# A change to a kernel

A Trainium2 kernel in Tile. Each change is traced through the code before it is run; then its result is given, and at the end why.

## The inputs

From the reference program:

~~~python
D_MODEL = 1024
BATCH = 1
SEQ = 512
DEPTH = 1
N_BRANCH = 4
BRANCH_W = D_MODEL // N_BRANCH
N_GROUPS = 4
GROUP_W = BRANCH_W // N_GROUPS
SHORTCONV_K = 3
GLA_CHUNK = 64
GLA_RANK = 16
GLA_TAU = 16.0
SGU_CHUNK = 128
LRU_CONV_K = 4
LRU_C = 8.0
N_MEM = 256
XA_HEADS = 4
XA_HEAD_DIM = D_MODEL // XA_HEADS
D_FF = ((8 * D_MODEL // 3 + 127) // 128) * 128
FFN_CONV_K = 3
N_NORMS = 7
EPS = 1e-6
IN_WIDTHS = (BRANCH_W, BRANCH_W, BRANCH_W,
             BRANCH_W, BRANCH_W, BRANCH_W, BRANCH_W, GLA_RANK,
             BRANCH_W, BRANCH_W,
             BRANCH_W, BRANCH_W)
D_IN = sum(IN_WIDTHS)
SPLIT_POINTS = tuple(int(v) for v in np.cumsum(IN_WIDTHS)[:-1])
kernel_name = 'hybrid_gated_parallel_mixer_trunk'
_drawn_inputs = setup_inputs
def setup_inputs(seed: int = 0) -> dict:
    key = jax.random.key(seed)
    ks = iter(jax.random.split(key, 40))
    L, D, W, G, C = DEPTH, D_MODEL, BRANCH_W, N_GROUPS, GROUP_W
    def nrm(shape, scale):
        return jax.random.normal(next(ks), shape, jnp.float32) * scale
    def gain(shape):
        return 1.0 + nrm(shape, 0.05)
    a8 = jax.random.uniform(next(ks), (L, W), jnp.float32, 0.9, 0.999)
    a_base = a8 ** (1.0 / LRU_C)
    lru_lambda = jnp.log(a_base) - jnp.log1p(-a_base)
    return {
        'x': nrm((BATCH, SEQ, D), 1.0),
        'mem': nrm((BATCH, N_MEM, D), 1.0),
        'norm_g': gain((L, N_NORMS, D)),
        'w_in': nrm((L, D, D_IN), D ** -0.5),
        'sc_conv_w': nrm((L, SHORTCONV_K, W), SHORTCONV_K ** -0.5),
        'gla_w_alpha': nrm((L, GLA_RANK, W), GLA_RANK ** -0.5),
        'gla_b_alpha': nrm((L, W), 0.5),
        'gla_norm_g': gain((L, W)),
        'sgu_ln_g': gain((L, W)),
        'sgu_ln_b': nrm((L, W), 0.02),
        'sgu_w': nrm((L, G, SGU_CHUNK, SGU_CHUNK), SGU_CHUNK ** -0.5),
        'sgu_b': 1.0 + nrm((L, G, SGU_CHUNK), 0.1),
        'lru_conv_w': nrm((L, LRU_CONV_K, W), LRU_CONV_K ** -0.5),
        'lru_conv_b': nrm((L, W), 0.02),
        'lru_w_a': nrm((L, G, C, C), C ** -0.5),
        'lru_b_a': nrm((L, W), 0.1),
        'lru_w_x': nrm((L, G, C, C), C ** -0.5),
        'lru_b_x': nrm((L, W), 0.1),
        'lru_lambda': lru_lambda,
        'w_gate': nrm((L, D, N_BRANCH * D), D ** -0.5),
        'b_gate': nrm((L, N_BRANCH, D), 0.1),
        'w_branch': nrm((L, N_BRANCH, W, D), W ** -0.5),
        'w_mix_out': nrm((L, D, D), D ** -0.5),
        'xa_wq': nrm((L, D, D), D ** -0.5),
        'xa_wkv': nrm((L, D, 2 * D), D ** -0.5),
        'xa_wo': nrm((L, D, D), D ** -0.5),
        'ffn_w_up': nrm((L, D, 2 * D_FF), D ** -0.5),
        'ffn_conv_w': nrm((L, FFN_CONV_K, 2 * D_FF), FFN_CONV_K ** -0.5),
        'ffn_conv_b': nrm((L, 2 * D_FF), 0.02),
        'ffn_w_down': nrm((L, D_FF, D), D_FF ** -0.5),
    }
def setup_inputs(seed=0):
    import zlib
    import numpy as np
    out = dict(_drawn_inputs(seed))
    spreads = {}
    factors = {'gla_norm_g': 4.345,
     'sgu_ln_g': 3.545,
     'sgu_ln_b': 8.0,
     'lru_b_a': 8.0,
     'lru_b_x': 8.0,
     'ffn_conv_b': 4.104}
    for name, (base, spread) in spreads.items():
        noise = np.random.default_rng([zlib.crc32(name.encode()), seed]).standard_normal(out[name].shape)
        drawn = base * np.exp(spread * noise) if base else spread * noise
        out[name] = __import__('jax').numpy.asarray(drawn.astype(out[name].dtype))
    for name, factor in factors.items():
        out[name] = (out[name] * factor).astype(out[name].dtype)
    return out
~~~

## The kernel

This version passes the check below. Parts that the changes do not touch are left out, as marked.

~~~python
from contextlib import ExitStack, nullcontext
import concourse.bass as bass
import concourse.tile as tile
from concourse import mybir
from concourse.masks import make_identity
from concourse._compat import with_exitstack
F32 = mybir.dt.float32
F32R = mybir.dt.float32r
I32 = mybir.dt.int32
AF = mybir.ActivationFunctionType
ALU = mybir.AluOpType
AX = mybir.AxisListType
PSUM = bass.MemoryType.PSUM
P = 128
S = 512
D = 1024
KT = D // P
FF = 2816
NF = FF // P
NMEM = 256
EPS = 1e-6
NSLOT = 70
LOOK = 2
_PAR = {}
_off = 0
for _n, _w in (("norm", 7 * KT), ("scw", 6), ("balpha", 2), ("glang", 2), ("lcw", 8), ("lcb", 2),
               ("lba", 2), ("lbx", 2), ("bgate", 32), ("fcw", 3 * 2 * NF), ("fcb", 2 * NF)):
    _PAR[_n] = _off
    _off += _w
NPAR = _off
@with_exitstack
def tile_trunk(ctx: ExitStack, tc: tile.TileContext, a: dict, out: bass.AP):
    nc = tc.nc
    cp = ctx.enter_context(tc.tile_pool(name="cp", bufs=1))
    sp = ctx.enter_context(tc.tile_pool(name="sp", bufs=1))
    wp = ctx.enter_context(tc.tile_pool(name="wp", bufs=1))
    tp = ctx.enter_context(tc.tile_pool(name="tp", bufs=2))
    pp = ctx.enter_context(tc.tile_pool(name="pp", bufs=1, space=PSUM))
    scalar, vector, gpsimd, tensor, sync = nc.scalar, nc.vector, nc.gpsimd, nc.tensor, nc.sync
    free = list(range(NSLOT))
    held = {}
    serial = [0]
    def get(name, dt=F32):
        i = free.pop(0)
        serial[0] += 1
        t = sp.tile([P, S], dt, tag=f"s{i}", name=f"{name}_{serial[0]}")
        held[id(t)] = (i, t)
        return t
    def put(*ts):
        for t in ts:
            free.append(held.pop(id(t))[0])
    def bank(tag, name):
        serial[0] += 1
        return pp.tile([P, S], F32, tag=tag, bufs={"A": 2, "B": 4, "C": 2}[tag], name=f"{name}_{serial[0]}")
    def load_unit(ap, n):
        serial[0] += 1
        raw = wp.tile([P, 1024], F32, tag="raw", bufs=4, name=f"raw_{serial[0]}")
        hi = wp.tile([P, 1024], F32R, tag="whi", bufs=4, name=f"whi_{serial[0]}")
        lo = wp.tile([P, 1024], F32R, tag="wlo", bufs=4, name=f"wlo_{serial[0]}")
        sync.dma_start(raw[:, :n], ap)
        scalar.copy(hi[:, :n], raw[:, :n])
        vector.tensor_tensor(lo[:, :n], raw[:, :n], hi[:, :n].bitcast(F32), op=ALU.subtract)
        return lambda c0, c1: (hi[:, c0:c1], lo[:, c0:c1])
    js = (0, NF, 1, NF + 1)
    order = (2, 3, 0, 1)
    plan = [(a["w_in"][i], 1024) for i in range(18)]
    for kb in order:
        for m in range(KT):
            plan += [(a["w_br"][kb * 2 + m // 4], 1024)] if m % 4 == 0 else []
            plan += [(a["w_gate"][kb * KT + m], 1024)]
    for nm in ("w_mix", "w_k", "w_v", "w_q"):
        plan += [(a[nm][m], 1024) for m in range(KT)]
    plan += [(a["w_o"][m], 1024) for m in range(4)]
    plan += [(a["w_up"][j], 1024) for j in js[:3]]
    for f in range(2, NF):
        plan += [(a["w_up"][f], 1024), (a["w_up"][NF + f], 1024)]
    NP = NF // 2
    for c in (0, 1, 1):
        plan += [(a["w_down"][c * NP + i], 1024) for i in range(NP)]
    loaded, taken = [], [0]
    def prefetch(n):
        while len(loaded) < min(taken[0] + n, len(plan)):
            loaded.append(load_unit(*plan[len(loaded)]))
    def unit(ahead=LOOK):
        prefetch(1 + ahead)
        taken[0] += 1
        return loaded[taken[0] - 1]
    def unit_kept(ap, n=1024):
        serial[0] += 1
        raw = wp.tile([P, 1024], F32, tag="raw", bufs=4, name=f"raw_{serial[0]}")
        sync.dma_start(raw[:, :n], ap)
        ts = []
        for c in range(0, n, S):
            e = min(S, n - c)
            hi, lo = get("kwh", F32R), get("kwl", F32R)
            scalar.copy(hi[:, :e], raw[:, c:c + e])
            vector.tensor_tensor(lo[:, :e], raw[:, c:c + e], hi[:, :e].bitcast(F32), op=ALU.subtract)
            ts.append((hi, lo))
        def cols(c0, c1):
            hi, lo = ts[c0 // S]
            return hi[:, c0 % S:c0 % S + c1 - c0], lo[:, c0 % S:c0 % S + c1 - c0]
        return cols, [t for p in ts for t in p]
    def mm3(ps, w, x, first, last):
        tensor.matmul(ps, lhsT=w[0], rhs=x[0], start=first, stop=False)
        tensor.matmul(ps, lhsT=w[0], rhs=x[1], start=False, stop=False)
        tensor.matmul(ps, lhsT=w[1], rhs=x[0], start=False, stop=last)
    fibers = []
    def pump():
        if fibers:
            try:
                next(fibers[0])
            except StopIteration:
                fibers.pop(0)
    def drain():
        while fibers:
            pump()
    def dense(ps, wu, xs, width=P, base=0, first=True, last=True, tok=None):
        tok = slice(0, xs[0][0].shape[1]) if tok is None else tok
        n = len(xs)
        for k, (xh, xl) in enumerate(xs):
            c = base + k * width
            mm3(ps, wu(c, c + width), (xh[:, tok], xl[:, tok]), first and k == 0, last and k == n - 1)
            pump()
    def split(src, name, free_src=False):
        hi, lo = get(name + "h", F32R), get(name + "l", F32R)
        scalar.copy(hi, src)
        vector.tensor_tensor(lo, src, hi.bitcast(F32), op=ALU.subtract)
        if free_src:
            put(src)
        return hi, lo
    par = cp.tile([P, NPAR], F32, name="par")
    def pc(name, i):
        o = _PAR[name] + i
        return par[:, o:o + 1]
    def gcol(n, k):
        return pc("norm", n * KT + k)
    ident = cp.tile([P, P], F32, name="ident")
    make_identity(nc, ident)
    ones = cp.tile([P, 1], F32, name="ones")
    gpsimd.memset(ones, 1.0)
    epsc = cp.tile([P, 1], F32, name="epsc")
    gpsimd.memset(epsc, EPS)
    warm = tp.tile([P, 1], F32, tag="warm", bufs=1, name="warm")
    scalar.activation(warm, ones, AF.Sqrt)
    halfones = cp.tile([P, 2], F32, name="halfones")
    gpsimd.memset(halfones, 0.0)
    gpsimd.memset(halfones[0:64, 0:1], 1.0)
    gpsimd.memset(halfones[64:128, 1:2], 1.0)
    def rstd_tok(parts, name, red=None, width=D, t0=0, t1=4):
        red = ones if red is None else red
        w = red.shape[1]
        ps = bank("C", "sumtok")
        for t in range(t0, t1):
            for j, sq in enumerate(parts):
                tensor.matmul(ps[:, t * w:(t + 1) * w], lhsT=sq[:, t * P:(t + 1) * P], rhs=red,
                              start=j == 0, stop=j == len(parts) - 1)
        return rstd_of(ps, slice(t0 * w, t1 * w), name, width)
    def rstd_of(src, c, name, width=D):
        serial[0] += 1
        rs = tp.tile([P, 8], F32, tag="rs", bufs=4, name=f"{name}_{serial[0]}")
        scalar.activation(rs[:, c], src[:, c], AF.Sqrt, bias=epsc, scale=1.0 / width)
        vector.reciprocal(rs[:, c], rs[:, c])
        return rs
    class RowNorm:
        def __init__(self, src, n, name):
            self.src, self.n, self.name, self.todo = src, n, name, [(t, c) for t in range(n) for c in range(2)]
            self.parts = tp.tile([P, 2, 4], F32, tag="parts", bufs=2, name=f"{name}_parts")
        def step(self, count):
            for _ in range(count):
                t, c = self.todo.pop(0)
                row = get("row")
                sync.dma_start(row, self.src[t][:, c * S:(c + 1) * S])
                scalar.activation(row, row, AF.Square, accum_out=self.parts[:, c, t:t + 1])
                put(row)
        def rstd(self):
            self.step(len(self.todo))
            vector.tensor_add(self.parts[:, 0, 0:self.n], self.parts[:, 0, 0:self.n], self.parts[:, 1, 0:self.n])
            return rstd_of(self.parts[:, 0, :], slice(0, self.n), self.name)
    def bcast_tok(rs, w=1, t0=0, t1=4):
        ps = bank("C", "bctok")
        for t in range(t0, t1):
            for j in range(w):
                r = P // w
                tensor.matmul(ps[j * r:(j + 1) * r, t * P:(t + 1) * P],
                              lhsT=rs[:, t * w + j:t * w + j + 1].to_broadcast([P, r]), rhs=ident,
                              start=True, stop=True)
        return ps
    x = [get(f"x{k}") for k in range(KT)]
    VA = 256 + 16
    vps = [bank("B", f"va{t}") for t in range(4)]
    sps = [bank("A", f"sv{t}") for t in range(2)]
    gn0 = cp.tile([P, KT], F32, name="gn0")
# ... lines 193 to 195 left out
    def rows(ps, k, wpair, tiles):
        for i, (xi, wi) in enumerate(((0, 0), (1, 0), (0, 1))):
            for bk, t in zip(ps, tiles):
                tensor.matmul(bk[:, 0:wpair[wi].shape[1]], lhsT=xg[k][xi][:, t * P:(t + 1) * P], rhs=wpair[wi],
                              start=k == 0 and i == 0, stop=k == KT - 1 and i == 2)
    for k in range(KT):
        sync.dma_start(x[k], a["xT"][k])
        raw = wp.tile([P, 1024], F32, tag="raw", bufs=4, name=f"rawv{k}")
# ... lines 204 to 210 left out
        hi, lo = get("xgh", F32R), get("xgl", F32R)
        scalar.activation(hi, x[k], AF.Copy, scale=gn0[:, k:k + 1])
        wh = wp.tile([P, 1024], F32R, tag="whi", bufs=4, name=f"whv{k}")
        wl = wp.tile([P, 1024], F32R, tag="wlo", bufs=4, name=f"wlv{k}")
# ... lines 215 to 224 left out
        sh, sl = svw[-1][0][:, c], svw[-1][1][:, c]
# ... lines 226 to 238 left out
    altok = tp.tile([P, 64], F32, tag="altok", bufs=1, name="altok")
# ... lines 240 to 249 left out
        ps = bank("A", f"sv{t}")
# ... lines 251 to 263 left out
    def vtok(t, c0, c1):
        return vt[t // 2][:, (t % 2) * 256 + c0:(t % 2) * 256 + c1]
# ... lines 266 to 283 left out
    walpha = cp.tile([16, 256], F32, name="walpha")
# ... lines 285 to 288 left out
    causal = cp.tile([P, P], F32, name="causal")
# ... lines 290 to 296 left out
    R2 = range(2)
    def w_in(tag="A"):
        ps = bank(tag, "win")
        dense(ps, unit(), xg)
        return ps
    def normed(ps, name):
        t = get(name)
        vector.tensor_tensor(t, ps, rb0s, op=ALU.mult)
        return t
    mixed = []
    def sgu_fiber():
        vn = []
        for t in range(4):
# ... lines 310 to 314 left out
            st6 = tp.tile([P, 6], F32, tag="st6", name=f"st6_{t}")
            vector.bn_stats(st6, sv)
            mv = tp.tile([P, 2], F32, tag="mv", name=f"mv_{t}")
            vector.bn_aggr(mv, st6)
            sd = tp.tile([P, 1], F32, tag="sd", name=f"sd_{t}")
# ... lines 320 to 326 left out
        for _ in range(3):
# ... lines 328 to 348 left out
    gl_dl = [tp.tile([P, 8], F32, tag="dl", name=f"dl{p}") for p in R2]
    gl_r = []
    def decay_fiber():
# ... lines 352 to 358 left out
        ee = wp.tile([P, 1024], F32, tag="raw", bufs=4, name="ee")
# ... lines 360 to 362 left out
        scalar.activation(ee, ee, AF.Exp, scale=-1.0)
        scalar.activation(ee, ee, AF.Ln, bias=1.0)
# ... lines 365 to 377 left out
    def gla_fiber(p):
# ... lines 379 to 398 left out
        ss = [get("ss") for _ in R2]
        for t in ss:
            gpsimd.memset(t, 0.0)
        for _ in range(3):
# ... lines 403 to 413 left out
                def at(m):
                    return ss[m // 4][f, (m % 4) * P + hh * 64:(m % 4) * P + hh * 64 + 64]
# ... lines 416 to 429 left out
        for _ in range(6):
# ... lines 431 to 438 left out
        ps = bank("C", "hsum")
        for t in range(4):
            tensor.matmul(ps[:, 2 * t:2 * t + 2], lhsT=sq[:, t * P:(t + 1) * P], rhs=halfones, start=True, stop=True)
        rs = tp.tile([P, 8], F32, tag="rsg", name=f"rsg{p}")
# ... lines 443 to 449 left out
        for t in range(4):
            tt = slice(t * P, (t + 1) * P)
            tensor.matmul(rb[:, tt], lhsT=rw[:, tt], rhs=ident, start=True, stop=True)
        yield
        scalar.copy(sq, rb)
        vector.scalar_tensor_tensor(sq, o_ps, pc("glang", p), sq, op0=ALU.mult, op1=ALU.mult)
        put(*st, ktt, *ss, rw, gl_q[p], gl_k[p], gl_kte[p])
        while len(gl_r) <= p:
            yield
        vector.tensor_mul(sq, sq, gl_r[p])
        put(gl_r[p])
        y[1][p] = split(sq, "yb", True)
    lam = cp.tile([P, 2], F32, name="lam")
    la = [tp.tile([P, 2], F32, tag=f"la{i}", bufs=1, name=f"la{i}") for i in range(5)]
    pos8, neg8 = la[3], la[4]
    def lru_rate():
        sync.dma_start(lam, a["lam"])
        scalar.activation(la[0], lam, AF.Abs)
        scalar.activation(la[0], la[0], AF.Exp, scale=-1.0)
        vector.tensor_scalar(la[1], la[0], 2.0, None, op0=ALU.add)
        vector.reciprocal(la[1], la[1])
        vector.tensor_mul(la[0], la[0], la[1])
        vector.tensor_mul(la[1], la[0], la[0])
        vector.tensor_scalar(la[2], la[1], 1.0 / 17.0, 1.0 / 15.0, op0=ALU.mult, op1=ALU.add)
        for c in (13.0, 11.0, 9.0, 7.0, 5.0, 3.0, 1.0):
            vector.tensor_mul(la[2], la[2], la[1])
            vector.tensor_scalar(la[2], la[2], 1.0 / c, None, op0=ALU.add)
        vector.tensor_mul(la[2], la[2], la[0])
        vector.tensor_scalar(la[1], lam, -1.0, 0.0, op0=ALU.mult, op1=ALU.max)
        vector.scalar_tensor_tensor(la[1], la[2], 2.0, la[1], op0=ALU.mult, op1=ALU.add)
        vector.tensor_scalar(pos8, la[1], 8.0, None, op0=ALU.mult)
        vector.tensor_scalar(neg8, la[1], -8.0, None, op0=ALU.mult)
    def conv(dst, src, taps, wname, stride, off, bias):
        scalar.activation(dst, src, AF.Identity, bias=bias, scale=pc(wname, (taps - 1) * stride + off))
        for s in range(1, taps):
            vector.scalar_tensor_tensor(dst[:, s:S], src[:, 0:S - s], pc(wname, (taps - 1 - s) * stride + off),
                                        dst[:, s:S], op0=ALU.mult, op1=ALU.add)
    lru_h, lru_g = [None] * 2, []
    def lru_fiber(p, rx):
        xc = get("xc")
        conv(xc, rx, 4, "lcw", 2, p, pc("lcb", p))
        yield
        gr, gi = bank("C", "gr"), bank("C", "gi")
        for i, ps in enumerate((gr, gi)):
            for t in R2:
                tt = slice(t * 256, (t + 1) * 256)
                tensor.matmul(ps[:, tt], lhsT=lruw[:, i * 256 + p * P:i * 256 + (p + 1) * P], rhs=xc[:, tt],
                              start=True, stop=True)
        yield
        rr, ii = rx, get("ii")
        scalar.activation(rr, gr, AF.Sigmoid, bias=pc("lba", p))
        scalar.activation(ii, gi, AF.Sigmoid, bias=pc("lbx", p))
        vector.tensor_mul(xc, xc, ii)
        av = get("av")
        scalar.activation(av, rr, AF.Exp, scale=neg8[:, p:p + 1])
        scalar.activation(rr, rr, AF.Tanh, scale=pos8[:, p:p + 1])
        vector.tensor_mul(ii, av, av)
        vector.scalar_tensor_tensor(ii, ii, 1.0, rr, op0=ALU.add, op1=ALU.mult)
        scalar.activation(ii, ii, AF.Sqrt)
        vector.tensor_mul(xc, xc, ii)
        vector.tensor_tensor_scan(rr, av, xc, 0.0, op0=ALU.mult, op1=ALU.add)
        put(xc, ii, av)
        while len(lru_g) <= p:
# ... lines 513 to 515 left out
        put(rr)
        y[3][p] = split(gg, "yd", True)
    fibers += [decay_fiber(), sgu_fiber()]
    for p in R2:
# ... lines 520 to 526 left out
        ps = w_in("B")
        vector.scalar_tensor_tensor(gl_q[p], ps, 0.125, gl_q[p], op0=ALU.mult, op1=ALU.mult)
    for p in R2:
        rx = normed(w_in(), "rx")
        fibers.append(lru_fiber(p, rx))
        if p == 0:
            fibers.append(gla_fiber(0))
    fibers.append(gla_fiber(1))
    for p in R2:
        ps = w_in()
        vector.tensor_tensor(mixed[p], ps, mixed[p], op=ALU.mult)
        y[2][p] = split(mixed[p], "yc", True)
    for p in R2:
        gg = normed(w_in(), "gg")
        scalar.activation(gg, gg, AF.Gelu_apprx_tanh)
        lru_g.append(gg)
    sc = [normed(w_in(), "ac") for _ in R2]
    for p in R2:
        vector.tensor_mul(sc[p], sc[p], rb0s)
        ps = w_in()
        vector.tensor_tensor(sc[p], ps, sc[p], op=ALU.mult)
        cv = get("cv")
        conv(cv, sc[p], 3, "scw", 2, p, 0.0)
        vector.tensor_mul(cv, cv, rb0s)
        put(sc[p])
        sc[p] = cv
    for p in R2:
        ps = w_in()
        vector.tensor_tensor(sc[p], ps, sc[p], op=ALU.mult)
        y[0][p] = split(sc[p], "ya", True)
    for p in R2:
        r = normed(w_in(), "r")
        sg = get("sg")
        scalar.activation(sg, r, AF.Sigmoid)
        vector.tensor_mul(sg, sg, r)
        put(r)
        gl_r.append(sg)
    acc = [None] * KT
    merged = []
    for ki, kb in enumerate(order):
        for m in range(KT):
            if m % 4 == 0:
                wb = unit()
            wg = unit()
            gp = bank("A", "gate")
            dense(gp, wg, xg)
            if kb == 1:
                drain()
            bp = bank("C", "br")
            dense(bp, wb, y[kb], base=(m % 4) * 256)
            sg = normed(gp, "sg")
            scalar.activation(sg, sg, AF.Sigmoid, bias=pc("bgate", kb * KT + m))
            vector.tensor_tensor(sg, bp, sg, op=ALU.mult)
            if ki == 0:
                acc[m] = sg
            else:
                vector.tensor_add(acc[m], acc[m], sg)
                put(sg)
                if ki == 3:
                    merged.append(split(acc[m], "mg", True))
        for p in range(2):
            put(*y[kb][p])
    for t in xg:
        put(*t)
    put(rb0s, lruw, *vt)
    mm = [get("mem") for _ in range(4)]
    for j in range(4):
        sync.dma_start(mm[j], a["memT"][j])
    rsm = RowNorm(a["mem_rows"], 2, "rsm").rstd()
    rbm = bcast_tok(rsm, t1=2)
    mem = []
    for j in range(4):
        for i in range(2):
            c = slice(i * 256, (i + 1) * 256)
            vector.scalar_tensor_tensor(mm[j][:, c], mm[j][:, c], gcol(4, 2 * j + i), rbm[:, 0:256],
                                        op0=ALU.mult, op1=ALU.mult)
        mem.append(split(mm[j], "mem", True))
    memk = [(mem[k // 2][0][:, (k % 2) * 256:(k % 2 + 1) * 256],
             mem[k // 2][1][:, (k % 2) * 256:(k % 2 + 1) * 256]) for k in range(KT)]
    LO, HI = slice(0, 256), slice(256, S)
    HALF = (slice(0, S), slice(S, D))
    T4 = range(4)
    def gains(n):
        g2 = [get("gain") for _ in range(2)]
        for c in range(2):
            sync.dma_start(g2[c], a["g_rows"][n, HALF[c]].partition_broadcast(P))
        return g2
    class TokNorm:
        def __init__(self, name):
            self.ss = tp.tile([P, 8], F32, tag="tss", bufs=6, name=f"ss_{name}")
            self.rs = tp.tile([P, 4], F32, tag="trs", bufs=6, name=f"rs_{name}")
        def square(self, src, t, c):
            sq = get("sq")
            scalar.activation(sq, src, AF.Square, accum_out=self.ss[:, c * 4 + t:c * 4 + t + 1])
            put(sq)
        def add(self, t0, t1):
            vector.tensor_add(self.rs[:, t0:t1], self.ss[:, t0:t1], self.ss[:, 4 + t0:4 + t1])
        def root(self, t0, t1):
            r = self.rs[:, t0:t1]
            scalar.activation(r, r, AF.Sqrt, bias=epsc, scale=1.0 / D)
            vector.reciprocal(r, r)
        def col(self, t):
            return self.rs[:, t:t + 1]
    def tok_unit(ps, xs, ts, kp, wu):
        n = len(xs)
        for t in ts:
            tt = slice(t * P, (t + 1) * P)
            for i in range(2):
                k = 2 * kp + i
                mm3(ps[t], (xs[k][0][:, tt], xs[k][1][:, tt]), wu(i * S, (i + 1) * S), k == 0, k == n - 1)
    xt = [[get("xt") for _ in range(2)] for _ in T4]
    for t in T4:
        for c in range(2):
            sync.dma_start(xt[t][c], a["x_rows"][t][:, HALF[c]])
    g1 = gains(1)
    n1, n2 = TokNorm("n1"), TokNorm("n2")
    yt = [[None, None] for _ in T4]
    for c in range(2):
        ps = [bank("B" if c == 0 else "AACC"[t], "mo") for t in T4]
        for kp in range(4):
            tok_unit(ps, merged, T4, kp, unit())
        for t in T4:
            n1.square(ps[t], t, c)
            yt[t][c] = get("yt")
            vector.tensor_tensor(yt[t][c], ps[t], g1[c], op=ALU.mult)
            if t == 0:
                scalar.activation(warm, n1.ss[:, c * 4:c * 4 + 1], AF.Sqrt, scale=0.0, bias=epsc)
    for t in merged:
        put(*t)
    put(*g1)
    n1.add(0, 4)
    n1.root(0, 4)
    for c in range(2):
        for t in T4:
            vector.scalar_tensor_tensor(xt[t][c], yt[t][c], n1.col(t), xt[t][c], op0=ALU.mult, op1=ALU.add)
            put(yt[t][c])
            n2.square(xt[t][c], t, c)
    n2.add(0, 4)
    n2.root(0, 4)
    qs = cp.tile([P, 8], F32, name="qs")
    vector.tensor_scalar(qs[:, 0:4], n2.rs, 1.0 / 16.0, None, op0=ALU.mult)
    vector.tensor_scalar(qs[:, 4:8], n2.rs, -1.0 / 16.0, None, op0=ALU.mult)
    h2 = []
    def turn2(ks, tags):
        pss = []
        for k, tag in zip(ks, tags):
            ps = bank(tag, "h2T")
            for t in T4:
                tensor.transpose(ps[:, t * P:(t + 1) * P], xt[t][k // 4][:, (k % 4) * P:(k % 4 + 1) * P], ident)
            pss.append(ps)
        for k, ps in zip(ks, pss):
            hi, lo = get("h2h", F32R), get("h2l", F32R)
            scalar.activation(hi, ps, AF.Copy, scale=gcol(2, k))
            vector.scalar_tensor_tensor(lo, ps, gcol(2, k), hi.bitcast(F32), op0=ALU.mult, op1=ALU.subtract)
            h2.append((hi, lo))
    kk = [(get("kh", F32R), get("kl", F32R)) for _ in range(4)]
    for m in range(KT):
        ps = bank("A", "kT")
        dense(ps[:, 0:256], unit(), memk)
        c = slice((m % 2) * 256, (m % 2 + 1) * 256)
        hi, lo = kk[m // 2]
        scalar.copy(hi[:, c], ps[:, 0:256])
        vector.tensor_tensor(lo[:, c], ps[:, 0:256], hi[:, c].bitcast(F32), op=ALU.subtract)
        if m == 6:
            turn2(range(4), "BBBB")
    vv = [[None] * 2 for _ in range(2)]
    for cb in range(2):
        ps = [bank("B", "v") for _ in range(2)]
        for kp in range(4):
            wu = unit()
            for t in range(2):
                for i in range(2):
                    k = 2 * kp + i
                    tt = slice(t * P, (t + 1) * P)
                    mm3(ps[t], (memk[k][0][:, tt], memk[k][1][:, tt]), wu(i * S, (i + 1) * S),
                        k == 0, k == KT - 1)
        for t in range(2):
            vv[t][cb] = split(ps[t], "v")
        if cb == 0:
            turn2(range(4, 8), "AACC")
    for t in mem:
        put(*t)
    def wq(hd):
        q = []
        for i in range(2):
            ps = bank("A", "q")
            dense(ps, unit(), h2)
            q.append(split(ps, "q"))
            if hd == 0 and i == 0:
                scalar.activation(warm, ps[:, 0:1], AF.Exp, scale=0.0)
        return q
    def scores(hd, q):
        serial[0] += 1
        pr = tp.tile([P, 1024], F32, tag="pr", bufs=3, name=f"p_{serial[0]}")
        mx = tp.tile([P, 8], F32, tag="mx", bufs=4, name=f"mx_{serial[0]}")
        for t2 in range(2):
            ps = bank("C", "sc")
            for i in range(2):
                t = 2 * t2 + i
                tt = slice(t * P, (t + 1) * P)
                for d in range(2):
                    c = slice(d * 256, (d + 1) * 256)
                    mm3(ps[:, i * 256:(i + 1) * 256], (q[d][0][:, tt], q[d][1][:, tt]),
                        (kk[hd][0][:, c], kk[hd][1][:, c]), d == 0, d == 1)
            m2 = slice(2 * t2, 2 * t2 + 2)
            vector.reduce_max(mx[:, m2], ps.rearrange("p (t m) -> p t m", t=2), axis=AX.X)
            vector.tensor_mul(mx[:, m2], mx[:, m2], qs[:, 4 + 2 * t2:6 + 2 * t2])
            for i in range(2):
                t = 2 * t2 + i
                scalar.activation(pr[:, t * 256:(t + 1) * 256], ps[:, i * 256:(i + 1) * 256], AF.Exp,
                                  bias=mx[:, t:t + 1], scale=qs[:, t:t + 1], accum_out=mx[:, 4 + t:5 + t])
        vector.reciprocal(mx[:, 4:8], mx[:, 4:8])
        p3 = pr.rearrange("p (t m) -> p t m", t=4)
        vector.tensor_tensor(p3, p3, mx[:, 4:8].unsqueeze(2).to_broadcast([P, 4, 256]), op=ALU.mult)
        for d in range(2):
            put(*q[d])
        return pr
    def pv(hd, pr):
        pt = []
        banks = [bank("B", "pT") for _ in range(2)]
        for mt, ps in enumerate(banks):
            for t in range(4):
                tensor.transpose(ps[:, t * P:(t + 1) * P], pr[:, t * 256 + mt * P:t * 256 + (mt + 1) * P], ident)
        for ps in banks:
            pt.append(split(ps, "pt"))
        o = []
        for d in range(2):
            ps = bank("B", "oT")
            c0 = (hd % 2) * 256 + d * P
            for mt in range(2):
                vh, vl = vv[mt][hd // 2]
                mm3(ps, (vh[:, c0:c0 + P], vl[:, c0:c0 + P]), pt[mt], mt == 0, mt == 1)
            o.append(split(ps, "o"))
        for t in pt:
            put(*t)
        return o
    o = []
    qh, ph = {0: wq(0)}, {}
    def attend(hd):
        ph[hd] = scores(hd, qh.pop(hd))
        put(*kk[hd])
    for hd in range(4):
        if hd < 3:
            qh[hd + 1] = wq(hd + 1)
            if hd == 2:
                for t in h2:
                    put(*t)
        if hd < 2:
            attend(hd)
            if hd == 1:
                o += pv(0, ph.pop(0))
        elif hd == 2:
            attend(2)
            o += pv(1, ph.pop(1))
            attend(3)
    o += pv(2, ph.pop(2))
    o += pv(3, ph.pop(3))
    for t in range(2):
        for cb in range(2):
            put(*vv[t][cb])
    g3 = gains(3)
    n3, n4 = TokNorm("n3"), TokNorm("n4")
    ps = [bank("AACC"[t], "wo") for t in T4]
    for kp in range(4):
        tok_unit(ps, o, T4, kp, unit())
    kept = [unit_kept(a["w_o"][4 + kp]) for kp in range(4)]
    upw = [unit(0) for _ in js[:3]]
    upk = unit_kept(a["w_up"][js[3]])
    upw.append(upk[0])
    def wo_post(ps, t, c):
        n3.square(ps, t, c)
        if c == 1:
            n3.add(t, t + 1)
        yt[t][c] = get("yt")
        vector.tensor_tensor(yt[t][c], ps, g3[c], op=ALU.mult)
    for t in T4:
        wo_post(ps[t], t, 0)
        if t == 0:
            scalar.activation(warm, n3.ss[:, 0:1], AF.Sqrt, scale=0.0, bias=epsc)
    h3 = [(get("h3h", F32R), get("h3l", F32R)) for _ in range(KT)]
    hn = [[None, None] for _ in T4]
    def wo_tile(t, ps, kps):
        for kp in kps:
            tok_unit({t: ps}, o, (t,), kp, kept[kp][0])
    def residual2(t, ps):
        with tc.high_priority() if t != 2 else nullcontext():
            wo_post(ps, t, 1)
            n3.root(t, t + 1)
            for c in range(2):
                vector.scalar_tensor_tensor(xt[t][c], yt[t][c], n3.col(t), xt[t][c], op0=ALU.mult, op1=ALU.add)
                put(yt[t][c])
                n4.square(xt[t][c], t, c)
            n4.add(t, t + 1)
            n4.root(t, t + 1)
            for c in range(2):
                hn[t][c] = get("hn")
                scalar.activation(hn[t][c], xt[t][c], AF.Copy, scale=n4.col(t))
    def turn3(t0):
        tok = slice(t0 * P, (t0 + 2) * P)
        for kp in range(4):
            ps = bank("AACC"[kp], "h3T")
# ... lines 828 to 832 left out
            with tc.high_priority():
                for i in range(2):
                    k = 2 * kp + i
                    src = ps[:, i * 256:(i + 1) * 256]
                    hi, lo = h3[k]
                    scalar.activation(hi[:, tok], src, AF.Copy, scale=gcol(5, k))
                    vector.scalar_tensor_tensor(lo[:, tok], src, gcol(5, k), hi[:, tok].bitcast(F32),
                                                op0=ALU.mult, op1=ALU.subtract)
        put(*hn[t0], *hn[t0 + 1])
    for t in T4:
        ps = bank("B", "wo")
        wo_tile(t, ps, range(4) if t < 3 else range(2))
        if t == 3:
            turn3(0)
            wo_tile(t, ps, (2, 3))
        residual2(t, ps)
    put(*g3)
    for t in o:
        put(*t)
    for c, ts in kept:
        put(*ts)
    def up_post(j, ps):
        c = get("c")
        conv(c, ps, 3, "fcw", 2 * NF, j, pc("fcb", j))
        return c
    def up(j):
        ps = bank("A", "up")
        dense(ps, unit(), h3)
        return up_post(j, ps)
    def gate_up(cg, cv):
        scalar.activation(cg, cg, AF.Gelu_apprx_tanh)
        vector.tensor_mul(cg, cg, cv)
        put(cv)
        return split(cg, "g", True)
    ups = [bank("B", "up") for _ in js]
    for tok in (LO, HI):
        for k in range(KT):
            if tok == LO and k == KT - 2:
                turn3(2)
            for i in range(4):
                mm3(ups[i][:, tok], upw[i](k * P, (k + 1) * P), (h3[k][0][:, tok], h3[k][1][:, tok]),
                    k == 0, k == KT - 1)
    put(*upk[1])
    prefetch(3)
    g = [None] * NF
    for f in range(2, NF):
        cg = up(f)
        cv = up(NF + f)
        g[f] = gate_up(cg, cv)
        if f in (3, 5):
            i = f - 3
            cg, cv = up_post(js[i], ups[i]), up_post(js[i + 1], ups[i + 1])
            g[f // 2 - 1] = gate_up(cg, cv)
    for t in h3:
        put(*t)
    g6 = gains(6)
    n5 = TokNorm("n5")
    def down_post(ps, t, c):
        n5.square(ps, t, c)
        if c == 1:
            n5.add(t, t + 1)
        yt[t][c] = get("yt")
        vector.tensor_tensor(yt[t][c], ps, g6[c], op=ALU.mult)
    def finish(t):
        n5.root(t, t + 1)
        for c in range(2):
            vector.scalar_tensor_tensor(yt[t][c], yt[t][c], n5.col(t), xt[t][c], op0=ALU.mult, op1=ALU.add)
            sync.dma_start(out[t][:, HALF[c]], yt[t][c])
        put(*yt[t])
    ps = [bank("B", "dn") for _ in range(4)]
    for fp in range(NP):
        tok_unit(ps, g, T4, fp, unit())
    for t in range(4):
        down_post(ps[t], t, 0)
        if t == 0:
            scalar.activation(warm, n5.ss[:, 0:1], AF.Sqrt, scale=0.0, bias=epsc)
    for ts, tag in (((0, 1), "A"), ((2, 3), "C")):
        ps = {t: bank(tag, "dn") for t in ts}
        wus = []
        for fp in range(NP):
            wus.append(unit(3 if fp < NP - 2 else 2))
            if fp < NP - 2:
                tok_unit(ps, g, ts, fp, wus[-1])
        for t in ts:
            for fp in (NP - 2, NP - 1):
                tok_unit(ps, g, (t,), fp, wus[fp])
            down_post(ps[t], t, 1)
            finish(t)
def _layout(inp):
    import numpy as np
    i = {k: np.asarray(v) for k, v in inp.items()}
    def mt(w, width=P):
        k, m = w.shape
        return np.ascontiguousarray(
            w.reshape(k // P, P, m // width, width).transpose(2, 1, 0, 3).reshape(m // width, P, (k // P) * width))
    def cols(v):
        v = v.reshape(-1, v.shape[-1])
        return v.reshape(v.shape[0], -1, P).transpose(2, 0, 1).reshape(P, -1)
    d = {}
    d["xT"] = np.ascontiguousarray(i["x"][0].T).reshape(KT, P, S)
    d["memT"] = np.ascontiguousarray(
        i["mem"][0].T.reshape(4, 2, P, NMEM).transpose(0, 2, 1, 3)).reshape(4, P, 2 * NMEM)
    w = i["w_in"][0]
    names = ("ab", "ac", "ax", "q", "k", "v", "r", "alr", "su", "sv", "rx", "rg")
    widths = (256,) * 7 + (16,) + (256,) * 4
    seg, o = {}, 0
    for n, wd in zip(names, widths):
        seg[n] = w[:, o:o + wd]
        o += wd
    d["w_in"] = mt(np.concatenate([seg[n] for n in ("k", "q", "rx", "su", "rg", "ac", "ax", "ab", "r")], axis=1))
    d["x_rows"] = i["x"][0].reshape(4, P, D)
    d["mem_rows"] = i["mem"][0].reshape(2, P, D)
    def moving(w):
        k, m = w.shape
        return np.ascontiguousarray(
            w.reshape(k // 256, 2, P, m // S, S).transpose(3, 0, 2, 1, 4).reshape(-1, P, 2 * S))
    d["w_vs"] = np.concatenate([seg["v"], seg["alr"], seg["sv"]], axis=1).reshape(KT, P, 528)
    d["par"] = np.ascontiguousarray(np.concatenate([
        cols(i["norm_g"][0]), cols(i["sc_conv_w"][0]), cols(i["gla_b_alpha"]), cols(i["gla_norm_g"]),
        cols(i["lru_conv_w"][0]), cols(i["lru_conv_b"]), cols(i["lru_b_a"]), cols(i["lru_b_x"]),
        cols(i["b_gate"][0]), cols(i["ffn_conv_w"][0]), cols(i["ffn_conv_b"])], axis=1))
    d["lam"] = np.ascontiguousarray(cols(i["lru_lambda"]))
    d["ln_g"] = i["sgu_ln_g"][0]
    d["ln_b"] = i["sgu_ln_b"][0]
    d["sgu_wT"] = np.ascontiguousarray(i["sgu_w"][0].transpose(2, 0, 1)).reshape(P, S)
    d["sgu_b"] = i["sgu_b"][0]
    d["lru_w_a"] = i["lru_w_a"][0]
    d["lru_w_x"] = i["lru_w_x"][0]
    d["w_alpha"] = i["gla_w_alpha"][0]
    d["w_gate"] = mt(i["w_gate"][0])
    d["w_br"] = np.ascontiguousarray(
        i["w_branch"][0].reshape(4, 2, P, 2, 4, P).transpose(0, 3, 2, 4, 1, 5)).reshape(8, P, 1024)
    d["w_mix"] = moving(i["w_mix_out"][0])
    d["w_q"] = mt(i["xa_wq"][0])
    d["w_k"] = mt(i["xa_wkv"][0][:, :D])
    d["w_v"] = moving(i["xa_wkv"][0][:, D:])
    d["w_o"] = moving(i["xa_wo"][0])
    d["w_up"] = mt(i["ffn_w_up"][0])
    d["w_down"] = moving(i["ffn_w_down"][0])
    d["g_rows"] = i["norm_g"][0]
    return {k: np.ascontiguousarray(v) for k, v in d.items()}
def kernel(**inputs):
    import numpy as _np
# ... lines 976 to 981 left out
    for name, v in _layout(inputs).items():
        arrays[f"in_{name}"] = v
        args[name] = nc.dram_tensor(f"in_{name}", v.shape, _mybir.dt.from_np(v.dtype), kind="ExternalInput").ap()
    out = nc.dram_tensor("out_y", (S // P, P, D), F32, kind="ExternalOutput").ap()
    with _tile.TileContext(nc) as tc:
        tile_trunk(tc, args, out)
    r = _run(nc, [arrays], core_ids=[0])
    return _np.ascontiguousarray(_np.asarray(r.results[0]["out_y"]).reshape(1, S, D))
~~~

## The check

Each version is built for the chip and then run in the instruction-level simulator with its race detector on. The run must end, and the outputs must be finite and agree with the reference within bounds. A version can fail by a data race, a semaphore race, a deadlock, NaN or inf, wrong values, a read of memory that it has not written, or a refusal by the build. The simulator fills memory that was never written with NaN and refuses most reads of bytes that still belong to an earlier tile. Tile gives a tile its slot at its first write; tiles of one tag take their slots in the order in which the code first writes them, while other ready work may be reordered; a deadlock over slots is found when the kernel is built.

## Change 1, to the kernel above

~~~diff
--- before.py
+++ after.py
@@ -36,6 +36,7 @@
     wp = ctx.enter_context(tc.tile_pool(name="wp", bufs=1))
     tp = ctx.enter_context(tc.tile_pool(name="tp", bufs=2))
     pp = ctx.enter_context(tc.tile_pool(name="pp", bufs=1, space=PSUM))
+    dp = ctx.enter_context(tc.tile_pool(name="dp", bufs=1, space=bass.MemoryType.DRAM))
     scalar, vector, gpsimd, tensor, sync = nc.scalar, nc.vector, nc.gpsimd, nc.tensor, nc.sync
     free = list(range(NSLOT))
     held = {}
@@ -75,8 +76,11 @@
     for f in range(2, NF):
         plan += [(a["w_up"][f], 1024), (a["w_up"][NF + f], 1024)]
     NP = NF // 2
-    for c in (0, 1, 1):
-        plan += [(a["w_down"][c * NP + i], 1024) for i in range(NP)]
+    wsum = dp.tile([2 * NP, P, 1024], F32, name="wsum")
+    for i in range(NP):
+        plan += [(a["w_down"][i], 1024), (wsum[i], 1024)]
+    for i in range(NP):
+        plan += [(wsum[NP + i], 1024), (a["w_down"][NP + i][:, S:2 * S], S)]
     loaded, taken = [], [0]
     def prefetch(n):
         while len(loaded) < min(taken[0] + n, len(plan)):
@@ -561,6 +565,24 @@
         vector.tensor_mul(sg, sg, r)
         put(r)
         gl_r.append(sg)
+    quarters = {}
+    def sums_load(i):
+        q = [[get("wq") for _ in R2] for _ in R2]
+        for r in R2:
+            for c in R2:
+                gpsimd.dma_start(q[r][c], a["w_down"][c * NP + i][:, r * S:(r + 1) * S])
+        quarters[i] = q
+    def sums(i):
+        (b11, b12), (b21, b22) = quarters.pop(i)
+        vector.tensor_add(b11, b11, b12)
+        vector.tensor_add(b12, b12, b22)
+        vector.tensor_add(b22, b22, b11)
+        vector.tensor_add(b21, b21, b22)
+        gpsimd.dma_start(wsum[i][:, 0:S], b11)
+        gpsimd.dma_start(wsum[i][:, S:2 * S], b22)
+        gpsimd.dma_start(wsum[NP + i][:, 0:S], b21)
+        gpsimd.dma_start(wsum[NP + i][:, S:2 * S], b12)
+        put(b11, b12, b21, b22)
     acc = [None] * KT
     merged = []
     for ki, kb in enumerate(order):
@@ -568,6 +590,11 @@
             if m % 4 == 0:
                 wb = unit()
             wg = unit()
+            step = ki * KT + m - 5
+            if step >= 0 and step % 3 == 0:
+                sums_load(step // 3)
+            if step >= 2 and step % 3 == 2:
+                sums(step // 3)
             gp = bank("A", "gate")
             dense(gp, wg, xg)
             if kb == 1:
@@ -683,6 +710,10 @@
     for m in range(KT):
         ps = bank("A", "kT")
         dense(ps[:, 0:256], unit(), memk)
+        if m in (2, 4):
+            sums(8 + m // 2)
+        if m in (0, 2):
+            sums_load(9 + m // 2)
         c = slice((m % 2) * 256, (m % 2 + 1) * 256)
         hi, lo = kk[m // 2]
         scalar.copy(hi[:, c], ps[:, 0:256])
@@ -863,7 +894,20 @@
         scalar.activation(cg, cg, AF.Gelu_apprx_tanh)
         vector.tensor_mul(cg, cg, cv)
         put(cv)
-        return split(cg, "g", True)
+        return cg
+    gp1 = [None] * NP
+    def pair_up(i):
+        g0, g1 = g[2 * i], g[2 * i + 1]
+        hi, lo = get("gh", F32R), get("gl", F32R)
+        for j, t in enumerate((g0, g1)):
+            c = slice(j * 256, (j + 1) * 256)
+            scalar.copy(hi[:, c], t[:, LO])
+            vector.tensor_tensor(lo[:, c], t[:, LO], hi[:, c].bitcast(F32), op=ALU.subtract)
+        vector.tensor_sub(g1[:, LO], g0[:, LO], g1[:, LO])
+        vector.tensor_sub(g0[:, LO], g0[:, LO], g0[:, HI])
+        vector.tensor_sub(g0[:, HI], g1[:, HI], g0[:, HI])
+        vector.tensor_add(g1[:, LO], g1[:, LO], g0[:, HI])
+        gp1[i] = (hi, lo)
     ups = [bank("B", "up") for _ in js]
     for tok in (LO, HI):
         for k in range(KT):
@@ -883,41 +927,122 @@
             i = f - 3
             cg, cv = up_post(js[i], ups[i]), up_post(js[i + 1], ups[i + 1])
             g[f // 2 - 1] = gate_up(cg, cv)
+            if f == 5:
+                pair_up(0)
+        if f % 2 == 1:
+            pair_up(f // 2)
     for t in h3:
         put(*t)
     g6 = gains(6)
     n5 = TokNorm("n5")
-    def down_post(ps, t, c):
-        n5.square(ps, t, c)
-        if c == 1:
+    def down_post(t, c):
+        n5.square(yt[t][c], t, c)
+        if c == (1 if t < 2 else 0):
             n5.add(t, t + 1)
-        yt[t][c] = get("yt")
-        vector.tensor_tensor(yt[t][c], ps, g6[c], op=ALU.mult)
+        vector.tensor_tensor(yt[t][c], yt[t][c], g6[c], op=ALU.mult)
     def finish(t):
         n5.root(t, t + 1)
         for c in range(2):
             vector.scalar_tensor_tensor(yt[t][c], yt[t][c], n5.col(t), xt[t][c], op0=ALU.mult, op1=ALU.add)
             sync.dma_start(out[t][:, HALF[c]], yt[t][c])
         put(*yt[t])
-    ps = [bank("B", "dn") for _ in range(4)]
-    for fp in range(NP):
-        tok_unit(ps, g, T4, fp, unit())
-    for t in range(4):
-        down_post(ps[t], t, 0)
-        if t == 0:
-            scalar.activation(warm, n5.ss[:, 0:1], AF.Sqrt, scale=0.0, bias=epsc)
-    for ts, tag in (((0, 1), "A"), ((2, 3), "C")):
-        ps = {t: bank(tag, "dn") for t in ts}
-        wus = []
-        for fp in range(NP):
-            wus.append(unit(3 if fp < NP - 2 else 2))
-            if fp < NP - 2:
-                tok_unit(ps, g, ts, fp, wus[-1])
+    def product(ps, x, off, w, first, last, ts=(0, 1)):
         for t in ts:
-            for fp in (NP - 2, NP - 1):
-                tok_unit(ps, g, (t,), fp, wus[fp])
-            down_post(ps[t], t, 1)
-            finish(t)
+            tt = slice(off + t * P, off + (t + 1) * P)
+            mm3(ps[t], (x[0][:, tt], x[1][:, tt]), w, first, last)
+    T2 = (0, 1)
+    ops = {}
+    def second_a(i):
+        g0, g1 = g[2 * i], g[2 * i + 1]
+        r = get("r2")
+        hi, lo = get("sh", F32R), get("sl", F32R)
+        vector.tensor_add(r[:, HI], g0[:, LO], g1[:, HI])
+        scalar.copy(hi[:, LO], g0[:, HI])
+        scalar.copy(hi[:, HI], r[:, HI])
+        vector.tensor_sub(lo[:, LO], g0[:, HI], hi[:, LO].bitcast(F32))
+        vector.tensor_sub(lo[:, HI], r[:, HI], hi[:, HI].bitcast(F32))
+        put(r)
+        ops[i] = (hi, lo)
+    p1, p2, p6, p5 = ([bank(tag, "dn") for _ in T2] for tag in "BBCA")
+    second_a(0)
+    held_a = []
+    for i in range(NP):
+        wa, ws = unit(), unit()
+        if i + 1 < NP:
+            second_a(i + 1)
+        f, l = i == 0, i == NP - 1
+        todo = [(p1, gp1[i], 0, wa(0, S), f, l), (p2, gp1[i], 256, wa(S, 2 * S), f, l),
+                (p6, ops[i], 256, ws(S, 2 * S), f, l), (p5, ops[i], 0, ws(0, S), f, l)]
+        if i < NP - 2:
+            for p in todo:
+                product(*p)
+            put(*gp1[i], *ops.pop(i))
+        else:
+            held_a.append(todo)
+    d0, d1 = [get("d0") for _ in T2], [get("d1") for _ in T2]
+    for n in range(4):
+        for t in T2:
+            for todo in held_a:
+                product(*todo[n], ts=(t,))
+        for t in T2:
+            if n == 0:
+                yt[t][0] = get("yt")
+                scalar.copy(yt[t][0], p1[t])
+            elif n == 2:
+                vector.tensor_sub(d0[t], p6[t], yt[t][0])
+                vector.tensor_add(yt[t][0], yt[t][0], p2[t])
+                down_post(t, 0)
+                if t == 0:
+                    scalar.activation(warm, n5.ss[:, 0:1], AF.Sqrt, scale=0.0, bias=epsc)
+            elif n == 3:
+                vector.tensor_sub(d1[t], d0[t], p5[t])
+    for i in (NP - 2, NP - 1):
+        put(*gp1[i], *ops.pop(i))
+    def second_b(i):
+        g0, g1 = g[2 * i], g[2 * i + 1]
+        ah, al = get("sh", F32R), get("sl", F32R)
+        bh, bl = get("sh", F32R), get("sl", F32R)
+        scalar.copy(ah, g1)
+        vector.tensor_sub(al, g1, ah.bitcast(F32))
+        scalar.copy(bh[:, LO], g0[:, LO])
+        vector.tensor_sub(bl[:, LO], g0[:, LO], bh[:, LO].bitcast(F32))
+        put(g0, g1)
+        ops[i] = (ah, al), (bh, bl)
+    p3, p7, p4 = ([bank(tag, "dn") for _ in T2] for tag in "BBC")
+    second_b(0)
+    held_b = []
+    for i in range(NP):
+        wz, wb = unit(), unit()
+        if i + 1 < NP:
+            second_b(i + 1)
+        f, l = i == 0, i == NP - 1
+        ga, gb = ops[i]
+        todo = [(p3, ga, 0, wb(0, S), f, l), (p7, gb, 0, wz(S, 2 * S), f, l), (p4, ga, 256, wz(0, S), f, l)]
+        if i < NP - 2:
+            for p in todo:
+                product(*p)
+            put(*ga, *gb)
+        else:
+            held_b.append(todo)
+    for n in range(3):
+        for t in T2:
+            for todo in held_b:
+                product(*todo[n], ts=(t,))
+            if n == 0:
+                yt[t][1] = get("yt")
+                vector.tensor_sub(yt[t][1], d1[t], p3[t])
+                down_post(t, 1)
+                finish(t)
+            elif n == 1:
+                yt[t + 2][1] = d1[t]
+                vector.tensor_sub(d1[t], d1[t], p7[t])
+                vector.scalar_tensor_tensor(d0[t], d0[t], -1.0, p7[t], op0=ALU.mult, op1=ALU.add)
+                down_post(t + 2, 1)
+            else:
+                yt[t + 2][0] = d0[t]
+                vector.tensor_add(d0[t], d0[t], p4[t])
+                down_post(t + 2, 0)
+                finish(t + 2)
 def _layout(inp):
     import numpy as np
     i = {k: np.asarray(v) for k, v in inp.items()}
~~~

### Trace

1. The hunks, in order.
- New DRAM pool `dp`.
- Plan tail: `wsum` [22,128,1024] in DRAM; 44 units, alternating `w_down`/`wsum`.
- `sums_load`/`sums`: four `get` tiles, gpsimd DMAs, four adds, stores into `wsum`.
- Gate loop and kT loop call them.
- `gate_up` returns unsplit fp32; `pair_up` splits the LO halves and forms differences in place.
- FFN loop calls `pair_up`.
- Down projection becomes seven products p1..p7 on tags A, B, C, with `second_a`, `second_b`, held units, `d0`, `d1`.

2. Are all 11 sums made? `step` runs -5..26. Loads at steps 0,3,…,24 give i=0..8; sums at 2,5,…,26 give i=0..8. In kT: m=0 loads 9, m=2 sums 9 and loads 10, m=4 sums 10. Every `wsum` row is written before any plan load reads it; `wsum` is a pool tile, so Tile tracks those accesses. The DMAs are fp32 to fp32 between DRAM and SBUF, legal on gpsimd.

3. Layout. `moving` gives unit c·11+i = [row-tile r, 512 columns of half c], so `q[r][c]` = B_rc with r = feature tile 2i+r. After the adds:
- b11 = B11+B12 (T1)
- b12 = B12+B22
- b22 = B22+B11+B12
- b21 = B21+B22+B11+B12

`wsum[i]` = [B11+B12 | B11+B12+B22]; `wsum[NP+i]` = [sum of all four | B12+B22].

4. Activations. A11 = g0[LO], A12 = g1[LO], A21 = g0[HI], A22 = g1[HI]. `gp1` = [A11|A12], read before the overwrites. Then:
- g1[LO] = A11−A12
- g0[LO] = A11−A21
- g0[HI] = A22−A21
- g1[LO] = A11−A12+A22−A21

`second_a`: LO = A22−A21, HI = A11−A21+A22.

5. Products.
- p1 = A11B11, p2 = A12B21
- p6 = (A11−A21+A22)(B11+B12+B22)
- p5 = (A22−A21)(B11+B12)
- p3 = (A11−A12−A21+A22)B22; `wb(0,S)` is `w_down[NP+i][:, S:2S]` = B22
- p7 = (A11−A21)(B12+B22)
- p4 = A22(B11+B12+B21+B22)

6. Combination. C11 = p1+p2, correct, and `d0` = p6−p1 is traced before p2 is added into `yt`. `d1` = p6−p1−p5. Expanding, p6−p5 = A11(B11+B12+B22) + (A22−A21)B22, so d1 = A11B12 + (A11−A21+A22)B22.
- C12 = d1−p3 = A11B12 + A12B22, correct.
- C22 = d1−p7 = A21B12 + A22B22, correct.
- C21 = p7−d0+p4. Here d0 = A11(B12+B22) + (A22−A21)(B11+B12+B22), so p7−d0 = A21B11 − A22(B11+B12+B22); adding p4 leaves A21B11 + A22B21, correct.

Tokens t+2 correspond to HI. `n5.add` fires at c=1 for t<2 and at c=0 for t≥2, the later call in each case. At n==1, `yt[t+2][1]` aliases `d1[t]`, whose earlier read for C12 came at n==0.

7. `pair_up` schedule. f=3: g[2], g[3] and g[0] exist, pair_up(1). f=5: g[1] is made, pair_up(0), then pair_up(2). f=21 gives pair_up(10). All 11 are covered.

8. Operands. `hi`/`lo` are F32R tiles written by `scalar.copy` and vector subtract, as `split` does. `r[:, LO]` and `bh[:, HI]` stay unwritten; `r` is read only at HI, and p7 reads `gb` at offset 0, columns 0..255. The n=512 unit is read only through `wb(0,S)`. Every vector op has at most one PSUM input. Each product owns a whole bank, with `start` at i=0.

9. Slot count of `free` (70). In the down phase `xt` holds 8; `yt`, `hn`, `kept`, `o`, `h3` are returned. At f=21: xt 8 + h3 16 + g 22 + gp1 20 = 66, with `cv` transient and 2 more for pair_up(10): 68. After `put(h3)` 52, `g6` 54, two `ops` pairs plus `r` 59. Phase B holds ops 9 and 10: 8 + others, far under 70. In the gate loop the left-out lines hide the base count; the four extra tiles start at step 0 (ki=0, m=5) and the total cannot be formed. Visible in ki=3: xg 16, x 8 if still held, merged up to 16, y 4, rb0s, lruw, vt 4, wq 4, about 54.

10. PSUM. Phase A takes B×4 (p1, p2), C×2, A×2; earlier users (`ups` read at f=3 and 5, `up` banks) are released. Phase B: p3 takes the slots of p1 (read by the copy at n=0), p7 those of p2, p4 those of p6; all those readers are traced before.

11. Weight slots: `whi`/`wlo` have bufs=4 and `unit()` prefetches `LOOK`=2 beyond. Number the phase A units U0..U21. At i, after `wa, ws`, units up to U(2i+3) are loaded. At i=9 the loads reach U21, with U18..U21 live: 4 slots. At i=10, `unit()` for U20 loads U22, and for U21 loads U23, the first phase B units. U22's `scalar.copy(hi…)` and vector subtract need the slot of U18 (wa of i=9), freed only after the held p1 and p2 matmuls (n=0, 1). U23 needs the next slot to come free, that of U20 (wa of i=10), also after p1 and p2 (n=0, 1). Do those matmuls wait on anything behind the blocked loads? The held matmuls need gp1[9], gp1[10], ops[9], ops[10] (`second_a(10)` was traced at i=9, before U22), U18..U21 and banks already owned. No held matmul depends on the evacuations at n=0 or 2. The PE can finish them all, freeing U18..U21, with no cycle even in strict order.

12. Phase B, V0..V21 = U22..U43. The plan ends there, so nothing loads beyond V21. V20 and V21 load at i=9 and need the slots of V16 and V17, consumed at i=8. Held V18..V21 fill exactly 4 slots. In steady trips V(2i+2) waits on V(2i−1), whose product p3 at i−1 needs `second_b(i−1)`, traced earlier.

13. Cycle at the phase boundary? p3's first write needs p1 released by the scalar copy at n=0, traced after U22/U23's copies, which complete by step 11. `get` reuse: `d0`/`d1` take tags already put, whose readers were traced earlier; held `gp1`/`ops` are put only after their products. The slot of `raw` for U22 waits only on earlier splits.

14. Entry to the down phase. U0 and U1 are prefetched during the last `up` units, U1 = `wsum[0]`, long written. The gate-loop hold of `wb` over four `wg` loads is unchanged, since `wq` uses `sp` tags. Apart from one another, the vector adds in `sums` wait only on gpsimd loads traced two steps before.

15. Accuracy. Operands are summed in fp32 and split hi/lo; the scheme grows rounding by a small factor over three-term matmul error. The bound is not printed, but the result stays near fp32 level.

16. Weighing. The algebra is exact, all indices are covered, the banks and weight slots close. The riskiest access is the prefetch of U22/U23 against four held units; it is closed because `second_a(i + 1)` precedes those loads and the held products need no evacuation. The remaining risks are the unseen slot count in the gate loop and the DRAM round trip through `wsum`. The forecast is a pass.

Verdict before the run: it passes the check (chance of passing: 77 in 100).

### Result

The version passed the check.

## Why change 1 passed

A near version read memory that it had not written, or went out of bounds:

~~~text
RuntimeError: Attempt to read data for sbuf tensor d0_922_7326 (id: 1078) accessed memory that's potentially conflicting with
  - gh_757_5788 (line 47, id: 847)
~~~

From that version to this one:

~~~diff
--- before.py
+++ after.py
@@ -995,5 +995,5 @@
                 if t == 0:
                     scalar.activation(warm, n5.ss[:, 0:1], AF.Sqrt, scale=0.0, bias=epsc)
-            else:
+            elif n == 3:
                 vector.tensor_sub(d1[t], d0[t], p5[t])
     for i in (NP - 2, NP - 1):
~~~

The seven products recombine exactly, so the fragile place is the order of the evacuations in `for n in range(4)`. `d0` and `d1` come from `get`, which hands out slots that earlier tiles returned through `put`. `d0[t]` is first written at `n == 2`, by `vector.tensor_sub(d0[t], p6[t], yt[t][0])`. Its first read, `vector.tensor_sub(d1[t], d0[t], p5[t])`, sits under `elif n == 3:`, one trip later and after the held p5 matmuls. Trip n=1 evacuates nothing.

The near version has the same read under a bare `else:`, which matches n=1 as well as n=3. At n=1 it reads `d0[t]` before any write. The message names this: a read of `d0_922_7326` conflicts with `gh_757_5788`. `gh` is the `hi` tile of `pair_up`, likely one returned by `put(*gp1[i], *ops.pop(i))` for i from 0 to 8.

The deciding rule comes from the message: a read of bytes that still belong to an earlier tile is refused, as this one and most such reads are. The order of write and read comes from the code. By the code, the n=1 result in `d1` would be overwritten at n=3; that version on a chip is not run, and the simulator pass settles nothing about the chip.

The trace in hindsight. Step 6 decided it: the recombination recounts as exact, steps 2 and 7 hold, and so do the conclusions of steps 11 and 12 on the weight slots. Step 6 took `d1` = p6−p1−p5 without quoting `elif n == 3:`, and step 13 noted that `d0` reuses returned tags without checking its first write against its first read; step 16 therefore named the U22/U23 prefetch as riskiest and missed the access the near version breaks. Step 9 rested on left-out lines: whether `x` is still held, and "vt 4", a guess, since `vtok` indexes `vt[t // 2]`. Step 15 had no printed bound. The pass settles the 70-slot count, the `wsum` round trip and the accuracy in the simulator.

To carry over. Where a change spreads PSUM evacuations over an `if`/`elif` chain on a loop index, list which index values reach each branch, and check that every scratch tile taken from a reused slot is written before the first read of it, on an earlier trip or earlier in the same one.
